# A change to a kernel

A Trainium2 kernel in raw Bass. Each change is traced through the code before it is run; then its result is given, and at the end why.

## The inputs

From the reference program:

~~~python
D_MODEL = 1024
BATCH = 1
SEQ = 256
DEPTH = 2
N_EVEN = (DEPTH + 1) // 2
N_ODD = DEPTH // 2
MLA_HEADS = 8
MLA_Q_RANK = 384
MLA_KV_RANK = 256
MLA_NOPE = 64
MLA_ROPE = 32
MLA_V = 64
MLA_QK = MLA_NOPE + MLA_ROPE
Q_BLOCK = 128
RET_HEADS = 8
RET_DK = 64
RET_DV = 64
RET_CHUNK = 128
RET_DECAY_BASE = 5.0
GLA_HEADS = 4
GLA_DK = 128
GLA_DV = 256
GLA_GATE_RANK = 16
GLA_TAU = 16.0
GLA_CHUNK = 64
D_FF = 2816
CONV_W = 3
ROPE_THETA = 10000.0
EPS = 1e-6
EVEN_SPLIT = (MLA_Q_RANK, MLA_KV_RANK, MLA_ROPE,
              RET_HEADS * RET_DK, RET_HEADS * RET_DK, RET_HEADS * RET_DV, RET_HEADS * RET_DV)
EVEN_IN = MLA_Q_RANK + MLA_KV_RANK + MLA_ROPE + 2 * RET_HEADS * RET_DK + 2 * RET_HEADS * RET_DV
EVEN_OUT = MLA_HEADS * MLA_V + RET_HEADS * RET_DV
ODD_SPLIT = (GLA_HEADS * GLA_DK, GLA_HEADS * GLA_DK, GLA_HEADS * GLA_DV, GLA_HEADS * GLA_DV,
             GLA_GATE_RANK, GLA_GATE_RANK)
ODD_OUT = GLA_HEADS * GLA_DV
GRID_W = 64
CTX_LEN = 256
ATT_HEADS = 8
def setup_inputs(seed=0):
    out = dict(first_inputs(seed))
    for name, value in second_inputs(seed + 1).items():
        if name != "x":
            out[name + "_2"] = value
    return out
def setup_inputs(seed=0):
    import zlib
    import numpy as np
    out = dict(_drawn_inputs(seed))
    spreads = {}
    factors = {'mla_q_norm': 8.0,
     'mla_kv_norm': 8.0,
     'mla_q_head_norm': 8.0,
     'mla_k_head_norm': 8.0,
     'ret_out_norm': 4.107,
     'gla_b_gate_fwd': 3.365,
     'gla_b_gate_bwd': 3.527,
     'gla_out_norm': 3.943,
     'ffn_conv_b': 3.226,
     'norm1_g_2': 7.67,
     'norm2_g_2': 5.42,
     'conv_b_2': 64.0,
     'attn_sink_2': 8.0,
     'g_att_2': 8.0,
     'g_ml_2': 8.0,
     'b_router_2': 6.631,
     'final_g_2': 7.998}
    for name, (base, spread) in spreads.items():
        noise = np.random.default_rng([zlib.crc32(name.encode()), seed]).standard_normal(out[name].shape)
        drawn = base * np.exp(spread * noise) if base else spread * noise
        out[name] = jnp.asarray(drawn.astype(out[name].dtype))
    for name, factor in factors.items():
        out[name] = (out[name] * factor).astype(out[name].dtype)
    return out
~~~

## The kernel

This version passes the check below. Parts that the changes do not touch are left out, as marked.

~~~python
from collections import namedtuple
from contextlib import ExitStack
import numpy as np
import concourse.bass as bass
from concourse import mybir
from concourse.alu_op_type import AluOpType as ALU
ACT = mybir.ActivationFunctionType
AX = mybir.AxisListType
F32 = mybir.dt.float32
I32 = mybir.dt.int32
F32R = mybir.dt.float32r
BF16 = mybir.dt.bfloat16
P = 128
T = 256
TT = T // P
D = 1024
KD = D // P
F = 2816
KF = F // P
EPS = 1e-6
HUGE = 1e30
MH, MQK, MNOPE, MROPE, MV = 8, 96, 64, 32, 64
# ... lines 23 to 25 left out
RH, RD = 8, 64
GH, GK, GV, GC, GR, TAU = 4, 128, 256, 64, 16, 16.0
AH, AG, AD = 8, 2, 64
LH, LK, LV = 4, 64, 128
CAP = 15.0
NE = 8
IN2 = dict(q=0, k=512, v=640, conv=768, mv=1280, o=1792, g=2304)
SLOTS = 6
HIS = 3
SLOT = 2048
CPE = KF + KF // 2
COLS = {}
NCOLS = 0
# ... lines 39 to 42 left out
    COLS[_name] = NCOLS
# ... lines 44 to 54 left out
    CST[_name] = NCST
    NCST += _n
# ... lines 57 to 62 stand in the diff
    parts = piece if isinstance(piece, list) else [piece]
# ... lines 64 to 69 stand in the diff
    up = [[Piece(w, (0, x), r * 512, (r + 1) * 512, j * NM, (j + 1) * NM) for w in ("exp_w1_2", "exp_w3_2")]
          for j in range(NP) for r in range(2)]
# ... lines 72 to 81 stand in the diff
NORM = {"even": ONE, "ffn0": ONE, "odd": ONE, "ffn1": ONE, "n1_0": [(1, q) for q in range(4)] + ONE,
        "n2_0": [(hf, q) for q in range(4) for hf in range(2)], "n1_1": ONE + [(1, q) for q in range(4)],
        "n2_1": ONE, "final": ONE}
ROUTED = 80
MIXED = {"even": 0, "odd": 2, "mix0": 4, "mix1": 8}
def constants():
    c = np.zeros((P, NCST), np.float32)
    p = np.arange(P)
    def put(name, a):
        a = np.asarray(a, np.float32)
        a = a.reshape(a.shape[0], -1)
# ... lines 93 to 129 left out
        self.engine, self.sig, self.order, self.steps, self.told = engine, sig, sig(name), 0, {}
# ... lines 131 to 134 left out
    def tell(self, ins, name):
        ins.then_inc(self.sig(name), 1)
        self.told[name] = self.told.get(name, 0) + 1
        self.engine.wait_ge(self.sig(name), self.told[name])
    def wait(self, name, n):
        self.engine.wait_ge(self.sig(name), n)
def build(nc, A, out):
    ctx = ExitStack()
    with ctx:
# ... lines 144 to 146 left out
        def sig(name):
            if name not in sems:
                sems[name] = ctx.enter_context(nc.semaphore(name))
            return sems[name]
        def sb_twice(name, shape):
            at = -(-nc.sbuf_base // 32) * 32
            return sb(name, shape), nc.alloc_sbuf_tensor_at(name + "_r", shape, F32R, offset=at)
        ring, ring_lo = sb_twice("ring", [P, SLOTS, SLOT])
# ... lines 155 to 159 left out
        areaB, areaB_r = sb_twice("areaB", [P, 8192])
        temp = sb("temp", [P, 1024])
        cst = sb("cst", [P, NKEEP])
        cols = sb("cols", [P, NCOLS])
        rows = sb("rows", [P, NROWS])
        mods = sb("mods", [P, 2, 48, 2])
        stat = sb("stat", [P, 96])
        passes = sb("passes", [P, 2], I32)
        ps = ctx.enter_context(nc.psum_tensor("ps", [P, 8, 512], F32))
# ... lines 169 to 178 left out
        def area(t, at, *dims):
            n = int(np.prod(dims))
            names = "abcdef"[:len(dims)]
            v = t[:, at:at + n]
            if len(dims) > 1:
                v = v.rearrange(f"p ({' '.join(names)}) -> p {' '.join(names)}", **dict(zip(names, dims)))
            return v
# ... lines 186 to 224 left out
        aqT = area(areaB, 2048, 4, 2 * T)
        akT = area(areaB, 4096, 2, 2 * T)
        wmask = area(areaB, 5120, TT, T)
        lmask = area(hflat, 0, 2, TT, T)
        att_lo = area(areaA_r, 0, 4, 1280)
        gates = area(areaB, 6144, 4, 2 * T)
# ... lines 231 to 234 left out
        lw = [area(hflat, 2048, 4, T), area(areaB, 3072, 4, T)]
        lp = [area(hflat, 3072, 4, T), area(areaB, 4096, 4, T)]
# ... lines 237 to 243 stand in the diff
        hid = [area(areaA_r, 0, KF, P), area(areaB_r, 5376, KF, P)]
        pick = area(areaA_r, 2816, 2, TT, P)
        htok = [area(h_lo[:, 1, :, :].rearrange("p k t -> p (k t)"), 0, TT, D), area(areaA_r, 7168, TT, D)]
        yexp = [area(areaA_r, 9216, D), area(h_lo[:, 0, :, :].rearrange("p k t -> p (k t)"), 0, D)]
        wcur = stat[:, 80:82]
        put_back = area(areaB_r, 0, 2, T)
        moe_const = area(areaB, 4352, 2 * P)
        before, slots = moe_const[:, 0:P], moe_const[:, P:2 * P]
        xexp = [area(extra, 2048 * i, 2, KD, P) for i in range(2)]
        msil = area(temp, 0, 2, NM)
        mprod = area(temp, 512, 2, NM)
# ... lines 255 to 261 left out
        slot_full = [sig(f"slot{s}_full") for s in range(SLOTS)]
        chunk_used = sig("chunk_used")
        uses, bank_uses, turn = {}, [0] * 8, [0, 6]
        chunks = []
# ... lines 266 to 272 stand in the diff
        def lsteps(l):
            return [(sq, x, d) for sq in range(2 - l) for x in range(LH) for d in range(2)]
# ... lines 275 to 279 left out
        def halves(l):
# ... lines 281 to 287 left out
        def _(pe):
# ... lines 289 to 301 left out
            def chunk(src, n, pattern, **dims):
# ... lines 303 to 307 left out
                pe.wait_ge(slot_full[i % SLOTS], slot_loads[i % SLOTS])
# ... lines 309 to 332 left out
            def sum_squares(tag, a=0, b=None):
                steps = NORM[tag]
                for i in range(a, len(steps) if b is None else b):
                    if i == 0:
                        sum_squares.u = take("norm", tag, bank={"final": 4, "n1_0": 0}.get(tag))
                    u, hf = sum_squares.u, steps[i][0]
                    squared[0] += 1
                    pe.wait_ge(sig("square"), squared[0])
                    for kk in range(2):
                        m = mm(ps[:, u.bank, hf * T:(hf + 1) * T], ones, temp[:, (2 * (i % 2) + kk) * T:(2 * (i % 2) + kk + 1) * T],
                               i == 0 and kk == 0, kk == 1 and hf not in [x[0] for x in steps[i + 1:]])
                    if i < len(steps) - 1:
                        m.then_inc(sig("square_used"), 1)
                    else:
                        full(m, u)
# ... lines 348 to 383 left out
            def turn_mix(tag, src, fp, n, bank=None, warm=2):
# ... lines 385 to 387 left out
                for f in (2 * fp, 2 * fp + 1):
                    for t in range(TT):
                        at = (f % 2) * T + t * P
# ... lines 391 to 410 left out
            def parts(act_n, dve_n, layer):
                pe.wait_ge(sig("part_act"), PARTS[layer + "_act"] + act_n)
                pe.wait_ge(sig("part_dve"), PARTS[layer + "_dve"] + dve_n)
            def out_project(tag, w, halves, n, norm, pairs=False, early=False):
                first_split[tag] = len(splits)
                for c in range(4):
# ... lines 417 to 434 left out
                    if c in (1, 2):
                        sum_squares(norm, (c - 1) * halves, c * halves)
# ... lines 437 to 443 left out
            def ffn(tag, wa, wb, wd, halves, early=lambda: None, each=lambda m: None):
# ... lines 445 to 451 stand in the diff
                        u = take(tag, "up", m0, bank=m0 % 4)
                        for k in range(KD):
                            if m0 == 0:
# ... lines 455 to 460 left out
                    else:
                        for a in range(2):
                            u = take(tag, "up", m0, a, bank=2 * (m0 % 2) + a)
                            for k in range(KD):
                                if m0 == 0 and a == 0:
                                    wait_h(1, k, u)
                                m = mm3(ps[:, u.bank, :], lambda s: v[s][:, k, a, :], lambda s: hs[s][:, 0:2, k, :],
# ... lines 468 to 473 stand in the diff
                for c in range(KF // 2):
                    v = split_chunk(Piece(*wd, c * 256, (c + 1) * 256, 0, D), "p (k c) -> p k c", k=2)
                    tail = c == KF // 2 - 1
                    if tail:
                        early()
                    every = [(hf, m0) for hf in range(halves) for m0 in range(KD)]
                    order = [(kk, x) for x in every for kk in range(2)] if tail else [(kk, x) for kk in range(2) for x in every]
                    pe.wait_ge(sig("hidden_ready"), hidden[0] + 2 * c + (2 if tail else 1))
                    for n, (kk, (hf, m0)) in enumerate(order):
# ... lines 483 to 485 left out
                        if (hf, m0 // 2) not in us:
                            us[hf, m0 // 2] = take(tag, "down", hf, m0 // 2, bank=(4 + m0 // 2 + 4 * hf) % 8)
                        u = us[hf, m0 // 2]
                        m = mm3(ps[:, u.bank, (m0 % 2) * T:(m0 % 2 + 1) * T],
                                lambda s: v[s][:, kk, m0 * P:(m0 + 1) * P],
                                lambda s: (g1[s][:, kt, :] if halves == 1
                                           else g2r[s][:, kt % 4, hf * T:(hf + 1) * T]),
                                kt == 0 and m0 % 2 == 0, kt == KF - 1)
                        if kt == KF - 1 and m0 % 2 == 1:
                            full(m, u)
                    if not tail:
# ... lines 497 to 502 stand in the diff
                def scores(n):
# ... lines 504 to 536 left out
                scores(0)
                scores(1)
# ... lines 539 to 545 stand in the diff
                    if n in RET_AT:
                        turn_ret(*divmod(RET_AT.index(n), 2))
                pv(len(MLA) - 1)
            def attend_pairs(l):
                hv = halves(l)
# ... lines 551 to 600 left out
                    if n >= 2 and n % 2 == 1:
                        back(n // 2 - 1)
# ... lines 603 to 608 stand in the diff
                for m2 in range(2):
                    m = mm(ps[:, u.bank, 2 * m2:2 * m2 + 2], modrow[:, i % 2, m2 * P:(m2 + 1) * P], keep("modsel", 2))
                full(m, u)
            filled = [0]
            def fill(n):
                for i in range(filled[0], filled[0] + n):
                    l, c = divmod(i, MOD_PIECES // 2)
                    v = chunk(Piece("w_mod_2", l, 0, D, c * 256, (c + 1) * 256), SLOT, "p (k c) -> p k c", k=8)
                    u = take("mod", i, bank=7)
                    for half in range(2):
                        for strip in range(4):
                            k = 2 * strip + half
                            m = mm(ps[32 * strip:32 * strip + 32, u.bank, 0:256], cond32[:, k, :], v[:, k, :],
                                   half == 0, half == 1)
                    full(m, u)
                    release_with(u)
                    if i:
                        turn_mod(i - 1)
                filled[0] += n
            sum_squares("even")
# ... lines 629 to 635 left out
            for g in range(3):
                u = take("mla_cT", g)
                for j in (2 * g, 2 * g + 1):
                    for t in range(TT):
                        if j < 5:
                            at = (j % 2) * T + t * P
# ... lines 642 to 673 left out
            def ret_scores(p):
# ... lines 675 to 679 left out
                for s in range(TT):
                    for hd in range(2):
                        b0 = RD * hd
# ... lines 683 to 719 left out
            ret_back(3)
            turn_mix("even", mix0, 3, 6, 3, 8)
# ... lines 722 to 738 stand in the diff
            first_split["odd_in"] = len(splits)
            h_split(1)
            def odd_features(tag, a, b, size):
                us = []
                for half in range(2):
                    v = split_chunk(Piece("w_in_odd", 0, half * 512, (half + 1) * 512, a, b), "p (k c) -> p k c", k=4)
                    for f in range((b - a) // size):
                        if half == 0:
                            us.append(take(tag, f))
# ... lines 748 to 763 left out
            def gla_o(x):
# ... lines 765 to 767 left out
                for t in range(TT):
                    mm(ps[:, u.bank, t * GV:(t + 1) * GV], gA[:, x % 2, t, :],
                       po[:, t, ODD["v"] + x * GV:ODD["v"] + (x + 1) * GV], True, False)
                    for c, d in ((0, 1), (1, 1), (1, 0)) if t == 0 else ((2, 0), (3, 0), (2, 1)):
                        b0 = GC * (c % 2)
# ... lines 773 to 837 left out
            for l in range(2):
# ... lines 839 to 897 left out
                def row_max(n):
                    sq, x, d = steps[n]
                    if d == 0:
                        b0 = 64 * (x % 2)
# ... lines 902 to 934 left out
                    transpose_mix(l, f, mixed)
# ... lines 936 to 942 stand in the diff
            for k in range(KD):
# ... lines 944 to 1087 left out
        def _(sp):
            sp.dma_start(cst[:, :], A["consts"][:, 0:NKEEP]).then_inc(sig("cst_loaded"), 16)
            sp.dma_start(res[:, 0, :, :], A["xT"]).then_inc(sig("x_loaded"), 16)
            sp.dma_start(cols[:, :], A["cols"]).then_inc(sig("const_loaded"), 16)
            sp.dma_start(rows[:, :], A["rows"].partition_broadcast(P)).then_inc(sig("const_loaded"), 16)
            at = 0
            for n, (src, view, _, _) in enumerate(chunks):
                if n >= SLOTS:
                    sp.wait_ge(*chunks[n - SLOTS][2])
                end = at + P * size_of(src)
                sp.dma_start(view, A["stream"][at:end].rearrange("(p n) -> p n", p=P)).then_inc(slot_full[n % SLOTS], 16)
                at = end
            GROUP = NE // 2 * CPE
            def load_expert(group, n):
                e, c = divmod(n, CPE)
                slot = moe["plan"][n][0]
                sp.dma_start(ring[:, slot, :], A["experts"][group * (NE // 2) + e, c, :, :]).then_inc(slot_full[slot], 16)
            def opened(i, n):
                sem, value, per = moe["plan"][n - SLOTS][2]
                sp.wait_ge(sem, i * (per // 2) + value)
                sp.sem_inc(sig("slot_open"), 1)
            for n in range(SLOTS):
                sp.wait_ge(*chunks[moe["chunk"] + n - SLOTS][2])
# ... lines 1111 to 1125 left out
        def _(pool):
            C = A["consts"]
            pool.dma_start(posi[:, :], A["pos"]).then_inc(sig("pos_loaded"), 16)
# ... lines 1129 to 1138 left out
            pool.dma_start(areaB[:, 7424:7936], C[:, CST["relm"]:CST["relm"] + 512]).then_inc(sig("even_loaded"), 16)
            pool.wait_ge(sig("residual"), 1)
            pool.dma_start(areaB[:, 2048:3072], C[:, CST["gla_m"]:CST["gla_m"] + 1024]).then_inc(sig("gla_const"), 16)
            pool.memset(wg[0:2 * GR + 1, :, :], 0.0).then_inc(sig("gate_zero"), 1)
            pool.wait_ge(sig("gate_zero"), 1)
            for d, x in enumerate(("fwd", "bwd")):
                pool.dma_start(wg[GR * d:GR * d + GR, d, :], A[f"gla_w_gate_{x}"][0]).then_inc(sig("gla_const"), 16)
                pool.dma_start(wg[2 * GR:2 * GR + 1, d, :], A[f"gla_b_gate_{x}"]).then_inc(sig("gla_const"), 16)
            def split_hidden(n, src, hi, lo):
                pool.wait_ge(sig("ffn_val"), n + 1)
                pool.tensor_tensor(hi, src, ones[:, 0:1].broadcast_to([P, hi.shape[-1]]), ALU.mult).then_inc(sig("hidden_hi"), 1)
# ... lines 1150 to 1157 left out
            pool.wait_ge(sig("mod_done"), 1)
            pool.dma_start(res[:, 1, :, :], A["ctxT"]).then_inc(sig("ctx_loaded"), 16)
            pool.wait_ge(sig("residual"), 4)
            pool.dma_start(areaB[:, 5120:5632], C[:, CST["wmask"]:CST["wmask"] + 512]).then_inc(sig("wmask"), 16)
            for l in range(2):
                h_rest(2)
                pool.wait_ge(sig("proj_act"), PROJ[f"o{l}"])
# ... lines 1165 to 1170 stand in the diff
                            pool.wait_ge(*chunks[ffn2_down[0] + (m - 4) // 2][2])
                        split_hidden(2 * KF + m, g2[:, m, :], g2r[0][:, m % 4, :], g2r[1][:, m % 4, :])
            pool.wait_ge(sig("residual"), 7)
            pool.dma_start(moe_const, C[:, CST["before"]:CST["before"] + 2 * P]).then_inc(sig("moe_const"), 16)
            pool.wait_ge(sig("passes"), 1)
            n_passes = pool.value_load(passes[0:1, 0:1], min_val=1, max_val=2)
# ... lines 1177 to 1193 left out
        def free(lane, ins, u, name=None):
            ins.then_inc(bank_free[u.bank], 1)
            lane.engine.wait_ge(bank_free[u.bank], u.nth + 1)
            if name:
                lane.engine.sem_inc(sig(name), 1)
# ... lines 1199 to 1222 left out
        def _(act):
# ... lines 1224 to 1255 left out
            def attend_mla():
                for n, (t, hd) in enumerate(MLA):
# ... lines 1258 to 1261 left out
                    free(L, act.activation(mla_p[:, n % 3, :], ps[:, u.bank, 0:T], ACT.Exp, bias=stat[:, n:n + 1],
                                           scale=MQK ** -0.5, accum_out=stat[:, 16 + n:17 + n]), u, "att_p")
# ... lines 1264 to 1267 left out
                    if n - 1 in RET_AT:
                        t, g = divmod(RET_AT.index(n - 1), 2)
# ... lines 1270 to 1276 stand in the diff
                    u, j = look(act, "pair", l, "pT", n, 1), n // 2
                    if j >= 2:
# ... lines 1279 to 1281 left out
                for n, w in enumerate(hv):
                    L.wait("pair_m", 16 * l + n + 1)
                    for hd in range(2):
# ... lines 1285 to 1287 left out
                        free(L, act.activation(pair_p[:, 2 * (n % 2) + hd, 0:w.keys * P], ps[:, u.bank, 0:w.keys * P],
                                               ACT.Exp, bias=pair_neg[:, i:i + 1], scale=AD ** -0.5,
                                               accum_out=pair_den[:, i:i + 1]), u, "pair_p")
# ... lines 1291 to 1300 left out
            def weights_hi(j):
                n = splits[j]
                act.wait_ge(slot_full[n % SLOTS], chunks[n][3])
                if j >= HIS:
                    act.wait_ge(*chunks[splits[j - HIS]][2])
# ... lines 1306 to 1318 left out
            def pairs_hi(tag, fps, gain):
                for fp in fps:
# ... lines 1321 to 1325 left out
                    for f in (2 * fp, 2 * fp + 1):
                        L.tell(act.activation(h_hi[:, 0, f, :], ps[:, u.bank, (f % 2) * T:(f % 2 + 1) * T], ACT.Copy,
                                              scale=gain(f)), "mixT_hi")
            def mixT_hi(l, fs):
                nh = 2 - l
                for f in fs:
                    u = look(act, f"mix{l}", "mixT", f)
                    L.tell(act.activation(h_hi[:, 0:nh, f, :],
                                          ps[:, u.bank, 0:nh * T].rearrange("p (a b) -> p a b", a=nh), ACT.Copy,
                                          scale=mix_gain(l, f)), "mixT_hi")
            filled = [0]
            def turned_mod(i):
                l, c = divmod(i, MOD_PIECES // 2)
                u = look(act, "modT", i)
                free(L, copy(mods[:, l, 2 * c:2 * c + 2, :], ps[:, u.bank, 0:4].rearrange("p (a b) -> p a b", a=2)), u)
            def fill(n):
                for i in range(filled[0], filled[0] + n):
                    u = look(act, "mod", i)
                    free(L, copy(modrow[:, i % 2, :], ps[:, u.bank, 0:256]), u, "mod_row")
                    if i:
                        turned_mod(i - 1)
                filled[0] += n
# ... lines 1348 to 1374 left out
            for t in range(TT):
                for i, (a, n) in enumerate(((0, CQ), (CQ, CKV), (EVEN["kr"], MROPE))):
                    L.step(act.activation(qsq[:, 0:4, :].rearrange("p a b -> p (a b)")[:, 0:n], pe_[:, t, a:a + n], ACT.Square,
                                          accum_out=stat[:, 2 * i + t:2 * i + t + 1]))
# ... lines 1379 to 1422 left out
            for t in range(TT):
                for g in range(2):
                    u = look(act, "mla", "qT", t, g)
                    free(L, act.activation(qT[0:MQK, 4 * g:4 * g + 4, t * P:(t + 1) * P],
                                           ps[0:MQK, u.bank, :].rearrange("p (a b) -> p a b", a=4), ACT.Copy,
                                           scale=col("qh", 0)[0:MQK, :]), u, "mla_qT")
# ... lines 1429 to 1452 left out
            def project_out(tag, mixed, norm, n, after=None):
# ... lines 1454 to 1462 left out
                    hi_upto(after + 2)
# ... lines 1464 to 1478 stand in the diff
                        L.tell(act.activation(fsil[:, m % 2, 0:T], fconv[:, m % 2, 0:T], ACT.Silu), "silu1")
# ... lines 1480 to 1482 left out
            ffn1(0)
            j = first_split["odd_in"]
            root("odd")
            hi_upto(j + 2)
            fill(FILL["odd"])
            h_rounded(1)
            preload(ACT.Silu)
# ... lines 1490 to 1501 left out
            def gla_sq(x):
                u = look(act, "gla_o", x)
                for t in range(TT):
                    L.step(act.activation(temp[:, 0:GV], ps[:, u.bank, t * GV:(t + 1) * GV], ACT.Square,
                                          accum_out=stat[:, 4 * t + x:4 * t + x + 1]))
# ... lines 1507 to 1568 left out
            for l in range(2):
# ... lines 1570 to 1627 left out
                def sum_att(t):
                    L.wait("att_out", 4 * l + t + 1)
                    L.step(act.activation(temp[:, 128:640], mix2[:, t, 0:512], ACT.Square,
                                          accum_out=stat[:, 16 + t:17 + t]))
                def sum_ml(k):
                    sq, x, _ = steps[2 * k]
                    L.wait("ml_out", 8 * l + k + 1)
                    for t in (2 * sq, 2 * sq + 1):
                        L.step(act.activation(temp[:, 128:256], mix2[:, t, 512 + x * LV:512 + (x + 1) * LV], ACT.Square,
                                              accum_out=stat[:, 4 * t + x:4 * t + x + 1]))
# ... lines 1638 to 1669 left out
                    mix_att(tiles)
                project_out(f"out{l}", lambda: mixT_hi(l, range(4 if l == 0 else 0, 8)), f"n2_{l}", 2 - l,
# ... lines 1672 to 1677 stand in the diff
                            preload(ACT.Sqrt)
                        if m == CPE - 1:
                            hi_upto(first_split["in1"] + 1)
                        if m >= KF:
                            continue
# ... lines 1683 to 1689 stand in the diff
                    L.tell(copy(htok[0][:, t, 512 * g:512 * g + 512], ps[:, u.bank, :]), "htok_hi")
            L.wait("top_ready", 1)
            L.tell(act.activation(temp[:, 616:618], temp[:, 616:618], ACT.Exp), "top_exp")
# ... lines 1693 to 1695 left out
            def turned(i, n):
# ... lines 1697 to 1699 left out
            def expert_hi(i, n):
                s, loaded, _ = moe["plan"][n]
                act.wait_ge(slot_full[s], i * moe["per_slot"][s] + loaded)
                sem, value, per = moe["plan"][n - HIS][2]
                act.wait_ge(sem, i * per + (value if n >= HIS else value - per))
                copy(ring_hi[:, (moe["split"] + n) % HIS, :], ring[:, s, :]).then_inc(sig("weights_hi"), 1)
            def expert_out(e):
                act.activation(yexp[0], ps[:, 2:4, :].rearrange("p a b -> p (a b)"), ACT.Copy,
                               scale=wcur[:, e % 2:e % 2 + 1]).then_inc(sig("yexp_hi"), 1)
            act.wait_ge(sig("passes"), 1)
            n_passes = act.value_load(passes[0:1, 0:1], min_val=1, max_val=2)
            with act.Fori(0, n_passes) as i:
# ... lines 1712 to 1716 left out
                for e in range(NE):
# ... lines 1718 to 1721 left out
                    for c in range(CPE):
# ... lines 1723 to 1735 left out
                        act.activation(msil[:, b, :], ps[:, b, 0:NM], ACT.Silu).then_inc(sig("moe_silu"), 1)
# ... lines 1737 to 1744 left out
        def _(dve):
            L = Lane(dve, sig, "dve_step")
            S, TTN, TS, STT = L.step, dve.tensor_tensor, dve.tensor_scalar, dve.scalar_tensor_tensor
            def copy(dst, src):
                return dve.tensor_copy(dst, src)
            def bc(v, axis, shape):
                return v.unsqueeze(axis).broadcast_to(shape)
# ... lines 1752 to 1877 left out
            def pairs_lo(tag, fps, gain):
                for fp in fps:
                    u = look(dve, tag, "mixT", fp)
                    if gain(2 * fp) is None:
                        turned[0] += 1
                        L.wait("mixT_hi", turned[0])
# ... lines 1884 to 1887 left out
                    L.wait("mixT_hi", turned[0])
# ... lines 1889 to 1895 left out
            def mixT(l, fs):
                nh = 2 - l
                for f in fs:
                    u = look(dve, f"mix{l}", "mixT", f)
                    turned[0] += 1
                    L.wait("mixT_hi", turned[0])
# ... lines 1902 to 1905 left out
                    free(L, STT(out=dst, in0=ps[:, u.bank, 0:nh * T].rearrange("p (a b) -> p a b", a=nh),
# ... lines 1907 to 1912 stand in the diff
            norm(1, lambda hf, k: col("mix_even", k), split=True)
# ... lines 1914 to 2016 left out
            for n in range(6):
# ... lines 2018 to 2039 left out
                if n >= 2:
# ... lines 2041 to 2043 left out
                    L.tell(TTN(v, v, bc(stat[:, 4 * p:4 * p + 4].rearrange("p (t h) -> p t h", t=TT), 3, [P, TT, 2, RD]),
                               ALU.mult), "heads_mix")
            pairs_lo("even", (2, 3), lambda f: col("ret_g", f - 4))
            def add_out(tag, after):
                for m in range(KD):
# ... lines 2049 to 2051 left out
                    u = look(dve, tag, m)
                    free(L, TTN(res[:, 0, m, :], ps[:, u.bank, 0:T], res[:, 0, m, :], ALU.add), u,
# ... lines 2054 to 2069 stand in the diff
                lo_upto(j + 2)
                def product(m):
                    u = uses[f"ffn{l}", "up", m]
# ... lines 2073 to 2075 left out
                    free(L, TTN(fval[:, m % 2, :], ps[:, u.bank, T:2 * T], fsil[:, m % 2, 0:T], ALU.mult), u,
                         "ffn_val")
                for m in range(KF):
                    u = look(dve, f"ffn{l}", "up", m)
                    x, y = ps[:, u.bank, 0:T], fconv[:, m % 2, 0:T]
                    w = [col("conv_w", (3 * l + i) * KF + m) for i in range(3)]
                    S(TS(y, x, w[1], col("conv_b", KF * l + m), ALU.mult, ALU.add))
                    S(STT(out=y[:, 1:T], in0=x[:, 0:T - 1], scalar=w[0], in1=y[:, 1:T], op0=ALU.mult, op1=ALU.add))
                    L.tell(STT(out=y[:, 0:T - 1], in0=x[:, 1:T], scalar=w[2], in1=y[:, 0:T - 1],
                               op0=ALU.mult, op1=ALU.add), "conv1")
                    if m:
                        product(m - 1)
# ... lines 2088 to 2094 stand in the diff
                    u = look(dve, f"ffn{l}", "down", 0, q)
                    v = res[:, 0, 2 * q:2 * q + 2, :].rearrange("p a b -> p (a b)")
                    free(L, TTN(v, ps[:, u.bank, :], v, ALU.add), u, "res_part")
                dve.sem_inc(sig("residual"), 1)
            ffn1(0)
# ... lines 2100 to 2153 left out
            for n in range(2 * GH):
# ... lines 2155 to 2157 left out
                for i in (1, 2):
                    c = i if d == 0 else 3 - i
                    last = c * GC + GC - 1 if d == 0 else c * GC
                    u, at = look(dve, "gla_st", n, i % 2), GV * (i // 2)
# ... lines 2162 to 2187 left out
            for l in range(2):
# ... lines 2189 to 2332 left out
                for m in range(KD):
# ... lines 2334 to 2337 left out
                    for hf in range(nh):
                        v = res[:, hf, m, :]
                        ins = STT(out=v, in0=ps[:, u.bank, hf * T:(hf + 1) * T], scalar=gated(l, 2, hf, m), in1=v,
                                  op0=ALU.mult, op1=ALU.add)
# ... lines 2342 to 2347 left out
                dve.sem_inc(sig("residual"), 1)
                norm(nh, lambda hf, k: gated(l, 4, hf, k), lambda hf, k: gated(l, 3, hf, k), split=True)
                if l == 0:
# ... lines 2351 to 2362 stand in the diff
                        for q in range(4):
                            u = look(dve, "ffn2", "down", hf, q)
                            for i in range(2):
                                m = 2 * q + i
                                v = res[:, hf, m, :]
                                ins = STT(out=v, in0=ps[:, u.bank, i * T:(i + 1) * T], scalar=gated(l, 5, hf, m),
                                          in1=v, op0=ALU.mult, op1=ALU.add)
# ... lines 2370 to 2373 left out
                    dve.sem_inc(sig("residual"), 1)
# ... lines 2375 to 2440 left out
            with dve.Fori(0, n_passes) as i:
# ... lines 2442 to 2448 left out
                for e in range(NE):
# ... lines 2450 to 2453 left out
                    if e == NE - 1:
                        r_ = rank.rearrange("p t e -> p (t e)")
                        TS(r_, r_, -float(P), None, ALU.add).then_inc(sig("rank"), 1)
# ... lines 2457 to 2490 left out
            dve.sem_inc(sig("residual"), 1)
            norm(1, lambda hf, k: col("final", k), name="out_ready")
    return [c[0] for c in chunks]
STREAMED = ["w_in_even", "mla_w_uq", "mla_w_ukv", "w_out_even", "w_in_odd", "w_out_odd", "ffn_w_up", "ffn_w_down",
            "w_mod_2", "w_in_2", "w_out_2", "ffn_w1_2", "ffn_w3_2", "ffn_w2_2", "w_router_2"]
SMALL = ["gla_w_gate_fwd", "gla_b_gate_fwd", "gla_w_gate_bwd", "gla_b_gate_bwd"]
def kernel(**inputs):
# ... lines 2498 to 2501 left out
    I = {k: _np.asarray(v) for k, v in inputs.items()}
# ... lines 2503 to 2506 left out
    cond = _np.stack([I["c_2"].reshape(D), I["c_ctx_2"].reshape(D)], 0).reshape(2, KD, P).transpose(2, 1, 0)
    bg = _np.zeros((P, 8), _np.float32)
    bg[0:4] = I["b_gates_2"].reshape(2, 4, 4).transpose(2, 0, 1).reshape(4, 8)
    parts = [on_partitions(I["mix_norm_even"]), on_partitions(I["mix_norm_odd"]), on_partitions(I["ffn_norm"]),
             on_partitions(I["ffn_conv_w"]), on_partitions(I["ffn_conv_b"]), on_partitions(I["mla_q_norm"]),
             on_partitions(I["mla_kv_norm"]), on_partitions(I["ret_out_norm"]), on_partitions(I["gla_out_norm"]),
             on_partitions(I["norm1_g_2"]), on_partitions(I["norm2_g_2"]), on_partitions(I["b_mod_2"]),
             on_partitions(I["conv_w_2"]), on_partitions(I["conv_b_2"]), on_partitions(I["g_att_2"]),
             on_partitions(I["g_ml_2"]), on_partitions(I["final_g_2"]), cond.reshape(P, 16), bg,
             nope(I["mla_q_head_norm"]), nope(I["mla_k_head_norm"])]
    rows = [I["mla_q_head_norm"], I["mla_k_head_norm"], I["ret_theta_fwd"], I["ret_theta_bwd"], I["attn_sink_2"],
# ... lines 2518 to 2523 stand in the diff
    arrays["ctxT"] = _np.ascontiguousarray(I["ctx_2"].reshape(T, KD, P).transpose(2, 1, 0))
    arrays["consts"] = constants()
    arrays["experts"] = _np.stack([_np.stack([laid_out(I, piece).reshape(P, SLOT) for piece in expert_pieces(x)])
                                   for x in range(NE)])
    nc = _bacc.Bacc("TRN2", target_bir_lowering=False, num_devices=1)
    A, feed = {}, {}
    for name, a in arrays.items():
        feed[f"in_{name}"] = a
        A[name] = nc.dram_tensor(f"in_{name}", a.shape, _mybir.dt.from_np(a.dtype), kind="ExternalInput").ap()
    out = nc.dram_tensor("out_xT", (P, KD, T), F32, kind="ExternalOutput").ap()
    A["stream"] = nc.dram_tensor("in_stream", (sum(I[w].size for w in STREAMED) + 2 * D * (P - 16),), F32, kind="ExternalInput").ap()
# ... lines 2535 to 2538 left out
~~~

## The check

Each version is built for the chip and then run in the instruction-level simulator with its race detector on. The run must end, and the outputs must be finite and agree with the reference within bounds. A version can fail by a data race, a semaphore race, a deadlock, NaN or inf, wrong values, a read of memory that it has not written, or a refusal by the build. The simulator fills memory that was never written with NaN and refuses most reads of bytes that still belong to an earlier tile.

## Change 1, to the kernel above

~~~diff
--- before.py
+++ after.py
@@ -57,6 +57,7 @@
 NKEEP = CST["relp"]
 Use = namedtuple("Use", "bank nth")
 Piece = namedtuple("Piece", "name at row0 row1 col0 col1")
+Columns = namedtuple("Columns", "name at row0 row1 col0 col1")
 NP = KF // 2
 NM = 256
 def size_of(piece):
@@ -64,6 +65,10 @@
     return sum((p.row1 - p.row0) * (p.col1 - p.col0) for p in parts) // P
 def laid_out(weights, piece):
     parts = piece if isinstance(piece, list) else [piece]
+    if isinstance(parts[0], Columns):
+        p = parts[0]
+        turned = weights[p.name][p.at][p.row0:p.row1, p.col0:p.col1].T
+        return turned.reshape(-1, P, p.row1 - p.row0).transpose(1, 0, 2).reshape(-1)
     tiles = [weights[p.name][p.at][p.row0:p.row1, p.col0:p.col1].reshape(-1, P, p.col1 - p.col0) for p in parts]
     return np.stack(tiles, 2).transpose(1, 0, 2, 3).reshape(-1)
 def expert_pieces(x):
@@ -72,10 +77,10 @@
     return up + [Piece("exp_w2_2", (0, x), c * 256, (c + 1) * 256, 0, D) for c in range(KF // 2)]
 PROJ = {"even_in": 1, "odd_in": 2, "q0": 3, "kv0": 4, "mv0": 5, "o0": 6, "q1": 7, "kv1": 8, "mv1": 9, "o1": 10}
 HALVES = [16, 8]
-MOD_PIECES = 48
-FILL = {"attention": 16, "ret": 4, "ffn0": 9, "odd": 1, "gla_gates": 2, "gla": 8,
-        "odd_mix": 3, "ffn1": 5}
-FFN_FILL = [(2, 4, 7, 9, 12, 14, 17, 20), range(4, 18, 4)]
+MOD_PIECES = 20
+MLA_FILL = (2, 13)
+FILL = {"attention": len(MLA_FILL), "ret": 4, "odd": 1, "gla_gates": 2, "gla": 8, "odd_mix": 3}
+MOD_COLUMNS = [(0, c) for c in range(MOD_PIECES, 24)] + [(1, c) for c in range(24)]
 PARTS = {"even_act": 0, "even_dve": 0, "odd_act": 7, "odd_dve": 5}
 assert sum(FILL.values()) == MOD_PIECES
 ONE = [(0, q) for q in range(4)]
@@ -237,7 +242,9 @@
         h_hi = area(extra, 0, 2, KD, T)
         g1 = [area(areaA_r, i * KF * T, KF, T) for i in range(2)]
         g2 = area(areaA, 0, KF, 2 * T)
-        g2r = [area(areaB_r, 2048 + 4096 * i, 4, 2 * T) for i in range(2)]
+        g2r = [area(areaB_r, 1024 + 2048 * i, 4, 2 * T) for i in range(2)]
+        fsil2 = area(areaB, 0, 2, 2 * T)
+        cond_rows = area(areaB, 6144, 2, D)
         fconv = area(areaB, 0, 2, 512)
         fsil = area(areaB, 1024, 2, 512)
         fval = area(areaB, 6144, 2, T)
@@ -266,7 +273,7 @@
         slot_loads = [0] * SLOTS
         splits = []
         used = [0]
-        moe, ffn2_down = {}, []
+        moe, ffn2_down, mod_columns = {}, [], []
         first_split = {}
         block = ctx.enter_context(nc.Block())
         STILES = {0: [2, 3, 0, 1], 1: [2, 3]}
@@ -445,7 +452,6 @@
                 first_split[tag] = len(splits)
                 h_split(halves)
                 for m0 in range(KF):
-                    each(m0)
                     src = [Piece(*w, 0, D, c0 + m0 * P, c0 + (m0 + 1) * P) for w, c0 in (wa, wb)]
                     v = split_chunk(src, "p (k a c) -> p k a c", k=8, a=2)
                     if halves == 1:
@@ -468,6 +474,7 @@
                                         k == 0, k == KD - 1)
                             full(m, u)
                         release_with(u)
+                    each(m0)
                 us = {}
                 if halves == 2:
                     ffn2_down.append(len(chunks))
@@ -497,6 +504,7 @@
                         release(m)
                     else:
                         release_with(u)
+                    each(KF + c)
                 hidden[0] += KF
             hidden = [0]
             def attend_mla():
@@ -539,7 +547,8 @@
                 for n in range(len(MLA)):
                     if n + 2 < len(MLA):
                         scores(n + 2)
-                    fill(1)
+                    if n in MLA_FILL:
+                        fill(1)
                     turn_p(n)
                     if n:
                         pv(n - 1)
@@ -603,6 +612,13 @@
                 pv(len(hv) // 2 - 1)
                 back(len(hv) // 2 - 1)
             pe.wait_ge(sig("cst_loaded"), 16)
+            def load_columns(m):
+                if m < len(MOD_COLUMNS):
+                    i, (l, c) = len(chunks), MOD_COLUMNS[m]
+                    slot_loads[i % SLOTS] += 16
+                    mod_columns.append(i)
+                    chunks.append([Columns("w_mod_2", l, 0, D, c * 256, (c + 1) * 256), ring[:, i % SLOTS, :],
+                                   (sig("columns_used"), len(mod_columns)), slot_loads[i % SLOTS]])
             def turn_mod(i):
                 pe.wait_ge(sig("mod_row"), i + 1)
                 u = take("modT", i, bank=6)
@@ -722,17 +738,12 @@
             out_project("even_out", ("w_out_even", 0), 1, 2 * (MIXED["even"] + TT), "ffn0", True)
             def first_ffn(l):
                 sum_squares(f"ffn{l}", 2)
-                fill(FILL[f"ffn{l}"] - len(FFN_FILL[l]))
                 up = ("ffn_w_up", l)
-                def each(m):
-                    if m in FFN_FILL[l]:
-                        fill(1)
-                    if l == 1 and m == FFN_FILL[1][-1] + 1:
-                        turn_mod(MOD_PIECES - 1)
                 if l == 0:
-                    ffn("ffn0", (up, 0), (up, F), ("ffn_w_down", 0), 1, each=each)
+                    ffn("ffn0", (up, 0), (up, F), ("ffn_w_down", 0), 1)
                 else:
-                    ffn("ffn1", (up, 0), (up, F), ("ffn_w_down", 1), 1, lambda: sum_squares("n1_0", 0, 4), each)
+                    turn_mod(MOD_PIECES - 1)
+                    ffn("ffn1", (up, 0), (up, F), ("ffn_w_down", 1), 1, lambda: sum_squares("n1_0", 0, 4))
             first_ffn(0)
             sum_squares("odd")
             fill(FILL["odd"])
@@ -936,7 +947,7 @@
                 out_project(f"out{l}", ("w_out_2", l), 2 if l == 0 else 1, 16 + 8 * l, f"n2_{l}", early=l == 0)
                 sum_squares(f"n2_{l}", 4 if l == 0 else 2)
                 if l == 0:
-                    ffn("ffn2", (("ffn_w1_2", 0), 0), (("ffn_w3_2", 0), 0), ("ffn_w2_2", 0), 2)
+                    ffn("ffn2", (("ffn_w1_2", 0), 0), (("ffn_w3_2", 0), 0), ("ffn_w2_2", 0), 2, each=load_columns)
             us = [take("router", t) for t in range(TT)]
             v = chunk(Piece("w_router_2", 0, 0, D, 0, NE), 64, "p (k c) -> p k c", k=8)
             keep_warm(us[0], 10)
@@ -1165,6 +1176,9 @@
                 pool.wait_ge(sig("proj_dve"), PROJ[f"o{l}"])
                 pool.dma_start(hflat[:, 0:1024], C[:, CST["lmask"]:CST["lmask"] + 1024]).then_inc(sig("lmask"), 16)
                 if l == 0:
+                    pool.wait_ge(sig("residual"), 5)
+                    pool.dma_start(cond_rows.rearrange("p a b -> p (a b)"),
+                                   A["cond_rows"].partition_broadcast(P)).then_inc(sig("cond_loaded"), 16)
                     h_rest(2)
                     for m in range(KF):
                         if m >= 4:
@@ -1270,7 +1284,8 @@
                         u = look(act, "ret_T", t, g)
                         free(L, copy(rT[:, 4 * g:4 * g + 4, t * P:(t + 1) * P],
                                      ps[:, u.bank, :].rearrange("p (a b) -> p a b", a=4)), u, "ret_T")
-                    fill(1)
+                    if n in MLA_FILL:
+                        fill(1)
             def attend_pairs(l):
                 hv = halves(l)
                 def copy_pT(n):
@@ -1464,15 +1479,12 @@
                 root(norm, 2 * n)
             project_out("even_out", lambda: None, "ffn0", 1, first_split["ffn0"])
             def ffn1(l):
-                fill(FILL[f"ffn{l}"] - len(FFN_FILL[l]))
+                if l == 1:
+                    turned_mod(MOD_PIECES - 1)
+                    act.sem_inc(sig("mod_done"), 1)
                 j = first_split[f"ffn{l}"]
                 h_rounded(1)
                 for m in range(CPE):
-                    if m in FFN_FILL[l]:
-                        fill(1)
-                    if l == 1 and m == FFN_FILL[1][-1] + 1:
-                        turned_mod(MOD_PIECES - 1)
-                        act.sem_inc(sig("mod_done"), 1)
                     hi_upto(j + min(m + 3, CPE))
                     if m < KF:
                         L.wait("conv1", KF * l + m + 1)
@@ -1672,6 +1684,8 @@
                             first_split["ffn2"] if l == 0 else None)
                 if l == 0:
                     h_rounded(2)
+                    L.wait("cond_loaded", 16)
+                    L.tell(act.activation(cond_rows, cond_rows, ACT.Silu), "cond_silu")
                     for m in range(CPE):
                         hi_upto(first_split["ffn2"] + min(m + 3, CPE))
                         if m == KF:
@@ -1683,7 +1697,7 @@
                         u = look(act, "ffn2", "up", m, 0)
                         if m >= 2:
                             L.wait("ffn_val", 2 * KF + m - 1)
-                        free(L, act.activation(fsil[:, m % 2, :], ps[:, u.bank, :], ACT.Silu), u)
+                        free(L, act.activation(fsil2[:, m % 2, :], ps[:, u.bank, :], ACT.Silu), u)
             for t in range(TT):
                 for g in range(2):
                     u = look(act, "htok", t, g)
@@ -1907,6 +1921,7 @@
                                 scalar=mix_gain(l, f), in1=h_hi[:, 0:nh, f, :].bitcast(F32), op0=ALU.mult,
                                 op1=ALU.subtract), u, "mixT_ready")
             L.tell(dve.memset(cond32, 0.0), "setup_dve")
+            S(dve.memset(mods[:, :, :, :], 0.0))
             L.wait("const_loaded", 32)
             j = first_split["even_in"]
             lo_upto(j + 1)
@@ -2054,16 +2069,32 @@
                          "res_part" if m % 2 else None)
                 dve.sem_inc(sig("residual"), 1)
             add_out("even_out", "ffn0")
-            def modulations():
-                L.wait("mod_done", 1)
-                bm = cols[:, COLS["b_mod"]:COLS["b_mod"] + 96]
-                m = mods[:, :, :, :].rearrange("p l c x -> p (l c) x")
-                S(TTN(m, m, bc(bm, 2, [P, 96, 2]), ALU.add))
-                for l in range(2):
-                    for j, name in ((1, "norm1"), (4, "norm2")):
+            def scales(l, j0, j1, n):
+                m = mods[:, l, 8 * j0:8 * j1, 0:n]
+                b0 = COLS["b_mod"] + 48 * l
+                S(TTN(m, m, bc(cols[:, b0 + 8 * j0:b0 + 8 * j1], 2, [P, 8 * (j1 - j0), n]), ALU.add))
+                for j, name in ((1, "norm1"), (4, "norm2")):
+                    if j0 <= j < j1:
                         g = cols[:, COLS[name] + 8 * l:COLS[name] + 8 * l + 8]
-                        m = mods[:, l, 8 * j:8 * j + 8, :]
-                        S(STT(out=m, in0=m, scalar=1.0, in1=bc(g, 2, [P, 8, 2]), op0=ALU.add, op1=ALU.mult))
+                        m = mods[:, l, 8 * j:8 * j + 8, 0:n]
+                        S(STT(out=m, in0=m, scalar=1.0, in1=bc(g, 2, [P, 8, n]), op0=ALU.add, op1=ALU.mult))
+            def modulate(i):
+                if i < len(MOD_COLUMNS):
+                    l, c = MOD_COLUMNS[i]
+                    chunk = chunks[mod_columns[i]]
+                    if i == 0:
+                        L.wait("cond_silu", 1)
+                    dve.wait_ge(slot_full[mod_columns[i] % SLOTS], chunk[3])
+                    for a in range(2):
+                        for x in range(1 if l == 1 and c >= 8 else 2):
+                            S(dve.tensor_tensor_reduce(out=temp[:, :], in0=chunk[1][:, a * D:(a + 1) * D], in1=cond_rows[:, x, :],
+                                                       scale=1.0, scalar=0.0, op0=ALU.mult, op1=ALU.add,
+                                                       accum_out=mods[:, l, 2 * c + a, x:x + 1]))
+                    dve.sem_inc(sig("columns_used"), 1)
+                if i == len(MOD_COLUMNS) - 1:
+                    scales(0, 5, 6, 2)
+                    scales(1, 0, 2, 2)
+                    scales(1, 2, 6, 1)
             def ffn1(l):
                 j = first_split[f"ffn{l}"]
                 norm(1, lambda hf, k: col("ffn", 8 * l + k), split=True)
@@ -2088,7 +2119,8 @@
                     lo_upto(j + m + 3)
                 product(KF - 1)
                 if l == 1:
-                    modulations()
+                    L.wait("mod_done", 1)
+                    scales(0, 0, 5, 2)
                 lo_upto(j + CPE)
                 lo_upto(first_split["in0" if l else "odd_in"] + 1)
                 for q in range(4):
@@ -2351,12 +2383,14 @@
                     lo_upto(first_split["ffn2"] + 2)
                     for m in range(CPE):
                         if m >= KF:
+                            modulate(m)
                             lo_upto(first_split["ffn2"] + min(m + 3, CPE))
                             continue
                         u = look(dve, "ffn2", "up", m, 1)
                         ug = uses["ffn2", "up", m, 0]
                         dve.wait_ge(bank_free[ug.bank], ug.nth + 1)
-                        free(L, TTN(g2[:, m, :], ps[:, u.bank, :], fsil[:, m % 2, :], ALU.mult), u, "ffn_val")
+                        free(L, TTN(g2[:, m, :], ps[:, u.bank, :], fsil2[:, m % 2, :], ALU.mult), u, "ffn_val")
+                        modulate(m)
                         lo_upto(first_split["ffn2"] + m + 3)
                     lo_upto(first_split["in1"] + 1)
                     for hf in range(2):
@@ -2518,6 +2552,7 @@
             I["b_router_2"]]
     arrays = {w: _np.ascontiguousarray(I[w]) for w in SMALL}
     arrays["cols"] = _np.ascontiguousarray(_np.concatenate(parts, 1))
+    arrays["cond_rows"] = _np.concatenate([I["c_2"].reshape(-1), I["c_ctx_2"].reshape(-1)])
     arrays["rows"] = _np.concatenate([r.reshape(-1) for r in rows])
     arrays["pos"] = _np.ascontiguousarray(I["positions"].reshape(TT, P).T)
     arrays["xT"] = _np.ascontiguousarray(I["x"].reshape(T, KD, P).transpose(2, 1, 0))
~~~

### Trace

1. Hunks in order.
   - `Columns` is a new tuple. `laid_out` gains a transposed layout for it.
   - `MOD_PIECES` goes from 48 to 20, `FILL` shrinks, and `MOD_COLUMNS` names the other pieces.
   - `g2r` moves to areaB 1024.. and 3072... `fsil2` sits at areaB 0 and `cond_rows` at 6144.
   - `mod_columns` is a new list.
   - `each` is called after each up chunk and after each down chunk.
   - `attend_mla` fills only at steps 2 and 13.
   - `load_columns` adds entries to `chunks`, released by `columns_used`.
   - `first_ffn` loses its fills, and `turn_mod(MOD_PIECES - 1)` moves before ffn1.
   - Pool loads `cond_rows` after residual 5.
   - Act loses its ffn fills, turns the last piece early, applies Silu to `cond_rows`, and writes `fsil2`.
   - DVE clears `mods`, replaces `modulations` by `scales` and `modulate`, and reads `fsil2`.
   - The host adds the `cond_rows` array.

2. Counts. `FILL` sums to 2+4+1+2+8+3 = 20, which equals `MOD_PIECES`. `MOD_COLUMNS` has 4+24 = 28 entries, and 20+28 = 48 pieces is all of `w_mod_2`. `CPE` is 22+11 = 33, so `load_columns(m)` acts for m = 0..27: 22 in the up loop and 6 in the down loop. The stream size is unchanged.

3. Is the transposed layout right? A piece is 1024 by 256. Its transpose [256,1024] becomes [2,128,1024] and then [128,2,1024]. Partition p, block a holds column c·256+a·128+p over all 1024 rows; the two blocks are 2048 floats, one `SLOT`. DVE reads `chunk[1][:, a * D:(a + 1) * D]` and writes `mods[:, l, 2 * c + a, x:x + 1]`, the same chunk numbering as `turned_mod`. Condition order also matches: `cond` stacks c first and ctx second, and so does `arrays["cond_rows"]`. Right.

4. Which bytes do the new areas share? `fsil2` is 0..1024, `g2r` is 1024..3072 and 3072..5120, `wmask` is 5120..5632, and `cond_rows` is 6144..8192. These are disjoint, and `wmask` survives for layer 1. The old `gates` at 6144 belong to the mixer before the fifth residual, and Pool has `pool.wait_ge(sig("residual"), 5)`. Act waits `cond_loaded` 16 and applies Silu in place; DVE waits `cond_silu` 1 before the first read. `temp` as scratch for DVE is the less visible item, since the body of `norm` is left out.

5. Are all modulation values there in time? `scales(0, 0, 5, 2)` runs in ffn1 after `mod_done`, covering pieces 0..19, which are chunks 0..39 and j = 0..4. j = 5 of layer 0 comes from columns entries 0..3. `scales(0, 5, 6, 2)` follows entry 27, before the down products of ffn2 use `gated(l, 5, hf, m)`. For layer 1 the x=1 half is skipped for c ≥ 8, and `scales(1, 2, 6, 1)` touches only x=0. `mods` was cleared first. Nothing unwritten is read here.

6. Could the ring stall? In the up loop the order is U0, C0, U1, C1, and so on. C_m has offset 2m+1 and needs offset 2m-5, which is C_{m-3}, released by DVE at modulate(m-3). Act at trip m needs U_{m+2}, which lies behind C_{m+1}, and so needs modulate(m-2). That trip needs only Act's trip m-2. The chain always goes back to earlier trips, so no cycle shows. The move of `turn_mod` and `turned_mod` is made on both PE and Act, after the norm sums and before the up loop.

7. Who indexes `chunks` by arithmetic? `splits` and `mod_columns` store real indices. PE's `ffn2_down.append(len(chunks))` stores the index of the first down chunk, and Pool uses `chunks[ffn2_down[0] + (m - 4) // 2][2]`. That formula takes the down chunks to be consecutive. After the change the down loop calls `each(KF + c)` after every chunk. Call the base b:
   - b+0 = D0, b+1 = C22
   - b+2 = D1, b+3 = C23
   - b+4 = D2, b+5 = C24
   - b+6 = D3, b+7 = C25
   - b+8 = D4

8. What does each Pool wait now cover? Pool writes `g2r[0][:, m % 4, :]` and `g2r[1][:, m % 4, :]`. PE reads row `kt % 4`, with chunk Dc holding kt = 2c and 2c+1.
   - m=4,5: rows 0,1 last hold kt 0,1, read by D0. The wait is D0, which is correct.
   - m=6,7: rows 2,3 hold kt 2,3, read by D1. The wait is b+1, C22, that is `columns_used` at 23, a DVE count.
   - m=8,9: rows 0,1 hold kt 4,5, read by D2. The wait is b+2, only D1.
   - m=20,21: rows 0,1 hold kt 16,17, read by D8. The wait is b+8, only D4.

9. Does another line hold Pool back? `split_hidden` also waits `ffn_val`, which DVE raises in the up loop; `g2` has all 22 rows, so DVE is not held there by PE's down reads. `pe.wait_ge(sig("hidden_ready"), ...)` makes PE wait for Pool, the opposite direction. Does `columns_used` 23 imply D1 is finished? DVE reaches modulate(22) after the up products and the lo splits through D1. It waits only `slot_full` of C22, not PE's D1 matmuls. So the write for m=6 is unordered with D1's reads of row 2.

10. Does it occur in time? Take m=8 on its own. Once D1 is used, Pool may overwrite row 0 while D2, PE's next chunk, still has to read kt 4 from row 0. D2 reads all 16 (hf, m0) outputs for kk=0 and then 16 for kk=1, three products each. Nothing places those before Pool's write, so the conflicting accesses are concurrent in order, and wrong sums can follow.

11. Remaining places. `laid_out` and `size_of` handle `Columns`, because a namedtuple is not a list. `tensor_tensor_reduce` takes two SBUF inputs that start at partition 0 and an fp32 accumulator. The Trainium skill does not say how the builder takes its keywords. `cond_rows` is overwritten by layer 1 only after the modulations.

12. Weighing. Layout, coverage and ring order hold. The broken item is the Pool guard of `g2r`: interleaved columns entries shift `ffn2_down[0] + (m - 4) // 2` off the intended down chunk from m=6 onward. No other printed wait orders those writes against the PE reads, on any schedule. The forecast is a data race on `g2r` between Pool and PE in ffn2's down phase, met before the wrong values it could cause.

Verdict before the run: it fails with a data race (chance of passing: 4 in 100).

### Result

The version failed with a data race.

~~~text
RaceCondition: Single-core race (core 0)
WRITE(areaB_r_53) without proper synchronization with prior op READ(areaB_r_53) which is PE instruction #7244, but this WRITE is only synchronized with PE instructions through #7220.
Prior Instruction I-8335 :  PE Matmult out=[dt.float32@ps_set+3840:[[4096, 128], [1, 256]]] in=[dt.float32r@areaB_r_53_set+2048:[[8192, 128], [1, 256]], dt.float32r@ring_r_49_set+9088:[[12288, 128], [1, 128]]] start_tensor_calc=False stop_tensor_calc=False tile_size=(128, 128) tile_position=(0, 0) 
Current Instruction I-18230 :  PL TensorTensor wait:S[ffn_val]>=51 out=[dt.float32r@areaB_r_53_set+2048:[[8192, 128], [1, 512]]] in=[dt.float32@areaA_set+3072:[[11280, 128], [1, 512]], dt.float32@cst_set+128:[[955, 128], [0, 512]]] op=AluOpType.mult  update:S[hidden_hi]++1
~~~

## Trying a fix

Steps 7 and 8 found this. `ffn_val` >= 51 is m=6 in Pool's write; areaB_r +2048 is row 2 of `g2r[0]`. PE #7244 reads that row in D1, while b+1 is C22. Storing every down chunk's index restores the intended guard.

~~~diff
--- before.py
+++ after.py
@@ -477,7 +477,7 @@
                     each(m0)
                 us = {}
-                if halves == 2:
-                    ffn2_down.append(len(chunks))
                 for c in range(KF // 2):
+                    if halves == 2:
+                        ffn2_down.append(len(chunks))
                     v = split_chunk(Piece(*wd, c * 256, (c + 1) * 256, 0, D), "p (k c) -> p k c", k=2)
                     tail = c == KF // 2 - 1
@@ -1183,5 +1183,5 @@
                     for m in range(KF):
                         if m >= 4:
-                            pool.wait_ge(*chunks[ffn2_down[0] + (m - 4) // 2][2])
+                            pool.wait_ge(*chunks[ffn2_down[(m - 4) // 2]][2])
                         split_hidden(2 * KF + m, g2[:, m, :], g2r[0][:, m % 4, :], g2r[1][:, m % 4, :])
             pool.wait_ge(sig("residual"), 7)
~~~

Pool now waits D0 to D8 for m = 4 to 21, each the last reader of the rows it overwrites, and the list has eleven entries. PE needs only kt up to 2c+1 for Dc, whose guard is D(c-2), so no waiting cycle shows. The risk is a second fault hidden behind the race, likely around `temp` or the last columns entries; the lines of `norm` and `preload` are not printed. Chance of passing: 82 in 100.

The patched version gave wrong values.

~~~text
output 0 (1, 256, 1024): relative error 6.148e-01 (under 2e-2 is asked for); farthest at (0, 20, 604): 44.76057815551758 for -30.619747161865234
~~~

### A second try, on top of the first

The run reports no race, so the first fault is gone; wrong values that it hid now show. PE's `fill` and Act's `turned_mod` both take `l, c = divmod(i, MOD_PIECES // 2)`. With 48 pieces the divisor was 24, the pieces of one layer. The change set `MOD_PIECES` to 20, so the divisor is 10: i = 0..9 gives layer 0, c = 0..9, and i = 10..19 gives layer 1, c = 0..9. Layer 0 needs c = 0..19, as `MOD_COLUMNS` begins at (0, 20). Its chunks 20..39 stay at the zeros of the memset, and `scales(0, 0, 5, 2)` gives them only bias and gain. Step 5 took coverage from the count. A repair can divide by 24 in both places; raising `MOD_PIECES` would undo the split.

~~~diff
--- before.py
+++ after.py
@@ -629,5 +629,5 @@
             def fill(n):
                 for i in range(filled[0], filled[0] + n):
-                    l, c = divmod(i, MOD_PIECES // 2)
+                    l, c = divmod(i, 24)
                     v = chunk(Piece("w_mod_2", l, 0, D, c * 256, (c + 1) * 256), SLOT, "p (k c) -> p k c", k=8)
                     u = take("mod", i, bank=7)
@@ -1351,5 +1351,5 @@
             filled = [0]
             def turned_mod(i):
-                l, c = divmod(i, MOD_PIECES // 2)
+                l, c = divmod(i, 24)
                 u = look(act, "modT", i)
                 free(L, copy(mods[:, l, 2 * c:2 * c + 2, :], ps[:, u.bank, 0:4].rearrange("p (a b) -> p a b", a=2)), u)
~~~

Pieces 0..19 now fill chunks 0..39 of layer 0, and the 28 columns entries fill the other eight and all of layer 1, so each value needed is written once. The stream holds each piece of `w_mod_2` once and keeps its size. No wait, slot or bank changes, so the race-free order should stand. What remains is a second error in values, perhaps in how `tensor_tensor_reduce` sums; nothing printed points to one. Chance of passing: 90 in 100.

The patched version passed the check.

The run confirms both repairs together. The first patch alone had already ended the race, and the two divisor hunks were tested only as a pair. The patched version was not run on a chip. Both faults are cured: Pool again waits for the last reader of each row, and layer 0 gets its c = 10..19. No part of the change is given up. No other printed line divides `MOD_PIECES`. The first try's guess at `temp` or the last columns entries was not borne out.

## Why change 1 failed

A guard found as a base plus a number of down chunks holds only while the down chunks stand consecutively. Before the change the down chunks did, so `chunks[ffn2_down[0] + (m - 4) // 2][2]` reached the release of the intended chunk. At m=6 the wait fell on `columns_used`, a DVE count that is not ordered after D1's reads, so it could not stand in for PE's release. The Trainium skill's architecture page calls engines independent unless a semaphore stands between them, and unsynchronised access to one memory a real hazard, so a chip could multiply overwritten values.

The second fault has its own rule: a divisor that means the pieces of one layer may be taken as half the number of pieces that `fill` handles only while `fill` handles all the pieces of both layers. Before the change it did, and 48 // 2 is 24, so `divmod` gave the right layer and c.

The trace in hindsight. The forecast of a data race was right for the first run; steps 7 and 8 decided it. Three steps missed the second fault, which the next run showed as wrong values. Step 2, "20+28 = 48 pieces is all of `w_mod_2`": only 10+4+24 = 38 were distinct, since the ten that `fill` took for layer 1 are also in `MOD_COLUMNS`. Step 5, "covering pieces 0..19, which are chunks 0..39": layer 0 got only chunks 0..19 from them. Step 12 repeats the slip in "Layout, coverage and ring order hold": coverage did not. Step 9 rested partly on the left-out body of `lo_upto`; the message settles that nothing there orders D1.

To carry over. When a change inserts new entries into a shared chunk list, recompute every index formed as a base plus an offset; when it changes a count, recheck each divisor derived from that count.
